# A change to a kernel

A Trainium2 kernel in raw Bass. Each change is traced through the code before it is run; then its result is given, and at the end why.

## The inputs

From the reference program:

~~~python
D_MODEL = 1024
BATCH = 1
SEQ = 256
DEPTH = 2
DEC_BATCH = 8
DEC_SEQ = 1
PAST_LEN = 2048
PAGE_SIZE = 128
MIX_WIDTH = D_MODEL
BRANCH = MIX_WIDTH // 4
S5_CH = 16
S5_GROUPS = BRANCH // S5_CH
S5_STATE = 64
HG_HEADS = 4
HG_DK = BRANCH // HG_HEADS
HG_DV = BRANCH // HG_HEADS
GLA_HEADS = 4
GLA_DK = BRANCH // (2 * GLA_HEADS)
GLA_DV = BRANCH // GLA_HEADS
GLA_LOWRANK = 16
GLA_TAU = 16.0
RET_HEADS = 4
RET_DK = BRANCH // (2 * RET_HEADS)
RET_DV = BRANCH // RET_HEADS
GATED_CHUNK = 16
RET_CHUNK = 64
ROPE_BASE = 10000.0
EPS = 1e-6
SPLIT_WIDTHS = (BRANCH, BRANCH,
                BRANCH, BRANCH, BRANCH, BRANCH,
                GLA_HEADS * GLA_DK, GLA_HEADS * GLA_DK, BRANCH, GLA_LOWRANK, BRANCH,
                RET_HEADS * RET_DK, RET_HEADS * RET_DK, BRANCH, BRANCH)
N_IN = sum(SPLIT_WIDTHS)
kernel_name = 'hybrid_s5_hgrn2_gla_retnet_step'
~~~

The reference program's inputs, by name, type and shape:

~~~text
x_prompt: float32 [1, 256, 1024]
x_sample: float32 [8, 1, 1024]
state_s5_re: float32 [2, 8, 16, 64]
state_s5_im: float32 [2, 8, 16, 64]
state_hgrn: float32 [2, 8, 4, 64, 64]
state_gla: float32 [2, 8, 4, 32, 64]
state_ret: float32 [2, 8, 4, 32, 64]
norm_w: float32 [2, 1024]
final_norm_w: float32 [1024]
w_in: float32 [2, 1024, 3088]
w_out: float32 [2, 1024, 1024]
s5_lam_re: float32 [2, 16, 64]
s5_lam_im: float32 [2, 16, 64]
s5_log_step: float32 [2, 16]
s5_b_re: float32 [2, 16, 64, 16]
s5_b_im: float32 [2, 16, 64, 16]
s5_c_re: float32 [2, 16, 16, 64]
s5_c_im: float32 [2, 16, 16, 64]
s5_d: float32 [2, 256]
s5_w_glu: float32 [2, 256, 256]
hgrn_lb_logits: float32 [2, 256]
hgrn_norm_w: float32 [2, 256]
gla_w_gate_up: float32 [2, 16, 128]
gla_b_gate: float32 [2, 128]
gla_norm_w: float32 [2, 256]
ret_norm_w: float32 [2, 256]
~~~

## The kernel

This version passes the check below. Parts that the changes do not touch are left out, as marked.

~~~python
from contextlib import ExitStack
from math import factorial
import numpy as np
import concourse.bass as bass
from concourse import mybir
F32 = mybir.dt.float32
I32 = mybir.dt.int32
ALU = mybir.AluOpType
ACT = mybir.ActivationFunctionType
P = 128
DEPTH = 2
D = 1024
KT = D // P
TP = 256
NS = 8
TT = TP + NS
NCH = 25
NZ = 8
NP = NCH - NZ
BL = 32
NB = TP // BL
NL = 5
SL = 4
SC = TP // SL
S5T = 8
NPW = SL + 1
KH = KT // 2
RING = 12
EPS = 1e-6
LN2_HI, LN2_LO = 0.693359375, -2.12194440e-4
# ... lines 31 to 39 stand in the diff
     DEPTH * S5T]).tolist()
_CW = [("m64", 2), ("m32", 4), ("m2", 2), ("gamma", 1), ("mult", NPW + SC),
       ("ident", P), ("rot", P),
       ("cos", TT), ("sin", TT), ("kdec", TP), ("decay", 4 * TP),
       ("pair", P), ("sel_a", P), ("sel_b", P), ("mean64", P), ("rev", P), ("eye64", 64)]
CST_PARTS = ("m64", "ident", "cos", "decay")
CW = {}
_at = 0
for _n, _w in _CW:
    CW[_n] = (_at, _at + _w)
    _at += _w
CN = _at
CST_AT = [CW[_n][0] for _n in CST_PARTS] + [CN]
def constants():
# ... lines 54 to 62 left out
    half = 16
    rot = np.zeros((P, P))
    for i in p:
        if i % 32 < half:
            rot[i + half, i] = -1.0
        else:
            rot[i - half, i] = 1.0
# ... lines 70 to 77 left out
    t["mult"] = np.tile(np.concatenate([np.arange(NPW), np.arange(SC)])[None, :], (P, 1))
    pos = np.arange(TT)
    pos = np.where(pos < TP, pos, 2048).astype(np.float32)
    inv = (np.float32(10000.0) ** (-np.arange(half, dtype=np.float32) / np.float32(half))).astype(np.float32)
    ang = (pos[None, :] * inv[p % 32 % half][:, None]).astype(np.float32).astype(np.float64)
# ... lines 83 to 95 left out
def build(nc, xt, w_in, w_out, par_d, s5m, w_glu, w_up, s5_in, hg_in, gla_in, ret_in, cst, msk,
          y_out, s5p_out, hgp_out, glap_out, retp_out, s5s_out, hgs_out, glas_out, rets_out):
    with ExitStack() as ctx:
        def sb(name, *shape, dt=F32):
            return ctx.enter_context(nc.sbuf_tensor(name, [P, *shape], dt))
        def sem(name):
            return ctx.enter_context(nc.semaphore(name))
        x = sb("x", KT, TT)
        wring = sb("wring", RING, KH, P)
# ... lines 105 to 121 left out
        lr_t, rstd = u[:, 0, :], u[:, 1, :]
# ... lines 123 to 143 left out
        ss = sb("ss", 4, NS, 64)
        f4 = sb("f4", 4, NS)
        k4 = sb("k4", 4, NS)
        qs_hg = sb("qs_hg", 2, NS, 2)
        qs_gr = sb("qs_gr", 2, NS, 4)
# ... lines 149 to 154 left out
        sincos = sb("sincos", 2, LS, NPW)
# ... lines 156 to 179 left out
        sv = [lev[:, 512 * i:512 * i + 512] for i in range(4)]
        NY = S5T * (NS + SC)
        yb, yt2 = lev[:, 3072:3072 + NY], lev[:, 3072 + NY:3072 + 2 * NY]
        yg = u
        wg = s5m_t[:, 0:2, :, :].rearrange("p a s c -> p (a s c)").rearrange("p (k m c) -> p k m c", k=2, m=2)
        wup = sb("wup", DEPTH, P)
        glu = rqm
        pr = [ctx.enter_context(nc.psum_tensor(f"pr{i}", [P, 512], F32)) for i in range(3)]
        wk = ctx.enter_context(nc.psum_tensor("wk", [P, 5, 512], F32))
        def c(name):
            return cs[:, CW[name][0]:CW[name][1]]
        x_in = [sem(f"x_in{i}") for i in range(2)]
# ... lines 192 to 198 stand in the diff
        s5s_used, s5f_ready, r2_used = (sem(n) for n in ("s5s_used", "s5f_ready", "r2_used"))
        ss_in = sem("ss_in")
        out_sem = sem("out_sem")
        sum_ready, diag_used = sem("sum_ready"), sem("diag_used")
        half_done = sem("half_done")
        ms_done, proj_done, lrup_done, s5v_done, diag_done, lvl_done, tr_done, kv_done = (
            sem(n) for n in ("ms_done", "proj_done", "lrup_done", "s5v_done", "diag_done", "lvl_done", "tr_done", "kv_done"))
        rot_done, rsc_done, y_done, vb_done, o_done, rst_done, so_done, glu_done = (
            sem(n) for n in ("rot_done", "rsc_done", "y_done", "vb_done", "o_done", "rst_done", "so_done", "glu_done"))
        mean_done, var_done, out_done, gtr_done, kt_done = (
            sem(n) for n in ("mean_done", "var_done", "out_done", "gtr_done", "kt_done"))
        act_step, sq_ready, rstd_ready, chunk_evac, l_ready, k3_ready, eb_ready, qh_ready, tr_evac = (
            sem(n) for n in ("act_step", "sq_ready", "rstd_ready", "chunk_evac", "l_ready", "k3_ready", "eb_ready", "qh_ready", "tr_evac"))
        gtr_evac, sin_ready, y_evac, tanh_ready, glu_tanh, osq_ready, ors_ready, lb_act, lb2_act = (
            sem(n) for n in ("gtr_evac", "sin_ready", "y_evac", "tanh_ready", "glu_tanh", "osq_ready", "ors_ready", "lb_act", "lb2_act"))
        dve_step, h_ready, t_ready, ls_ready, tree_ready, op_ready, lvl_used = (
            sem(n) for n in ("dve_step", "h_ready", "t_ready", "ls_ready", "tree_ready", "op_ready", "lvl_used"))
        lb_ready, ph_ready, tab_ready, tmat_ready, u_ready, s5v_used, s_ready, qk_ready = (
            sem(n) for n in ("lb_ready", "ph_ready", "tab_ready", "tmat_ready", "u_ready", "s5v_used", "s_ready", "qk_ready"))
        s3_ready, rqm_ready, attr_ready, kvb_ready, ss_ready, tin_ready, yg_ready, vb_used, ym_ready = (
            sem(n) for n in ("s3_ready", "rqm_ready", "attr_ready", "kvb_ready", "ss_ready", "tin_ready", "yg_ready", "vb_used", "ym_ready"))
        o_ready, mean_used, mix_ready, out_used, fin_ready, st_ready, lm_ready, zero_ready = (
            sem(n) for n in ("o_ready", "mean_used", "mix_ready", "out_used", "fin_ready", "st_ready", "lm_ready", "zero_ready"))
        pool_step, bb_ready, ca_ready, fs_ready, vd_ready, q4_ready, s5s_part, set_ready = (
            sem(n) for n in ("pool_step", "bb_ready", "ca_ready", "fs_ready", "vd_ready", "q4_ready", "s5s_part", "set_ready"))
        def chain(eng, steps):
            last = [None, {}]
            def step(ins, signal=None):
                s = signal if signal is not None else steps
                n = last[1].get(s.name, 0) + 1
                last[1][s.name] = n
                ins.then_inc(s, 1)
                last[0] = (s, n)
            def settle():
                eng.wait_ge(*last[0])
# ... lines 234 to 244 left out
        def ring_free(eng, layer, i):
            i -= 3
            if i < 0:
                layer, i = layer - 1, i + USES
            if layer < 0:
                return
            if i < NCH:
                eng.wait_ge(chunk_evac, layer * NCH + i + 1)
            elif i < NCH + 2:
                eng.wait_ge(mean_used, layer * 2 + i - NCH + 1)
            elif i < NCH + 8:
                t = i - NCH - 2
                eng.wait_ge(ors_ready, layer * 8 + t + (1 if t < 4 else 2))
            else:
                eng.wait_ge(out_used, layer * KT + i - NCH - 8 + 1)
        def half_used(eng, j):
# ... lines 261 to 263 left out
            if j % 2 == 0:
                eng.wait_ge(half_done, j // 2 + 1)
            elif i < NCH:
                eng.wait_ge(proj_done, before * NCH + i + 1)
# ... lines 268 to 271 left out
        def ring_bank(layer, i):
            return pr[(layer * USES + i) % 3]
        block = ctx.enter_context(nc.Block())
        @block.sync
        def _(sp):
            def const(i):
                part = slice(CST_AT[i], CST_AT[i + 1])
                sp.dma_start(cs[:, part], cst[:, part]).then_inc(cst_in[i], 16)
            for i in range(2):
                half = slice(KT // 2 * i, KT // 2 * (i + 1))
                sp.dma_start(x[:, half, :], xt[:, half, :]).then_inc(x_in[i], 16)
            use = 0
            def chunk(src):
                nonlocal use
                for half in (slice(0, KH), slice(KH, KT)):
                    half_used(sp, use - RING)
                    sp.dma_start(wring[:, use % RING, :, :], src[:, half]).then_inc(w_in_sem[use % RING], 16)
                    use += 1
            for layer in range(DEPTH):
# ... lines 291 to 297 stand in the diff
                    if layer == 0 and i == 5:
                        sp.dma_start(s5i[:, :, :, :, :], s5_in).then_inc(small_in, 16)
                        sp.dma_start(masks[:, :, :], msk).then_inc(small_in, 16)
                    if layer == 0 and i in (7, 9):
                        const(2 if i == 7 else 3)
                    if i == 11:
                        if layer:
                            sp.wait_ge(state_out, 16 * 8 * layer)
                            sp.wait_ge(so_done, layer)
                        sp.dma_start(ss[:, 0:2, :, :], hg_in[layer]).then_inc(ss_in, 16)
                        sp.dma_start(ss[:, 2, :, :], gla_in[layer]).then_inc(ss_in, 16)
                        sp.dma_start(ss[:, 3, :, :], ret_in[layer]).then_inc(ss_in, 16)
                    if i == NCH - 3:
                        sp.wait_ge(bb_ready, layer + 1)
                        sp.wait_ge(ca_ready, layer + 1)
                        sp.dma_start(wg, w_glu[layer]).then_inc(wg_in, 16)
                for i in range(KT):
                    chunk(w_out[layer, i])
                    if i == 3 and layer + 1 < DEPTH:
                        sp.wait_ge(glu_done, layer + 1)
                        sp.dma_start(s5m_t[:, :, :, :], s5m[layer + 1]).then_inc(s5m_in, 16)
                    if i == 4:
                        sp.wait_ge(s5f_ready, layer + 1)
                        sp.wait_ge(s3_ready, layer + 1)
                        sp.wait_ge(ss_ready, layer + 1)
                        sp.wait_ge(st_ready, layer + 1)
                    if i >= 4:
                        states = ((s5p_out[layer], s5f[:, :, :]), (s5s_out[layer], s5n[:, :, :, :]),
                                  (hgp_out[layer], s3[:, 0:2, NB, :]), (glap_out[layer], s3[:, 2, NB, :]),
                                  (retp_out[layer], retf[:, :]), (hgs_out[layer], ss[:, 0:2, :, :]),
                                  (glas_out[layer], ss[:, 2, :, :]), (rets_out[layer], ss[:, 3, :, :]))
                        for dst, src in states[2 * (i - 4):2 * (i - 4) + 2]:
                            sp.dma_start(dst, src).then_inc(state_out, 16)
            sp.wait_ge(state_out, 16 * 8 * DEPTH)
            for k in range(0, KT, 2):
                sp.wait_ge(fin_ready, k + 2)
                sp.dma_start(y_out[:, k:k + 2, :], h[:, k:k + 2, :]).then_inc(out_sem, 16)
            sp.wait_ge(out_sem, 16 * KT // 2)
        @block.tensor
        def _(pe):
            use = [0]
            def product(layer, i, done, operand):
                ring_free(pe, layer, i)
                act_in = h if done is proj_done else zs
                for half in range(2):
                    slot = use[0] % RING
                    pe.wait_ge(w_in_sem[slot], 16 * (use[0] // RING + 1))
                    use[0] += 1
                    for n in range(KH):
                        k = KH * half + n
                        if operand is not None:
                            part_ready(pe, operand, k)
                        mm = nc.tensor.matmul(ring_bank(layer, i)[:, 0:TT], wring[:, slot, n, :], act_in[:, k, :],
                                              start=(k == 0), stop=(k == KT - 1))
                    mm.then_inc(done if half else half_done, 1)
            def mean_square(n):
                if n:
                    pe.wait_ge(sum_ready, n)
                    nc.tensor.matmul(wk[:, 0, 0:TT], ones_d[:, :], h[:, 0, :], start=True, stop=False)
                    pe.wait_ge(sq_ready, n * KT + KT)
                    nc.tensor.matmul(wk[:, 0, 0:TT], ones_d[:, :], h[:, KT - 1, :], start=False, stop=True).then_inc(ms_done, 1)
                    return
                for k in range(KT):
                    pe.wait_ge(sq_ready, k + 1)
                    mm = nc.tensor.matmul(wk[:, 0, 0:TT], ones_d[:, :], h[:, k, :], start=(k == 0), stop=(k == KT - 1))
# ... lines 363 to 373 stand in the diff
                pe.wait_ge(attr_ready, layer + 1)
                for r in range(4):
                    for n in range(4):
                        src = (bb_re, bb_im)[r // 2][:, 4 * (r % 2) + n, :, :]
                        mm = nc.tensor.transpose(wk[:, r, P * n:P * n + P], src.rearrange("p j c -> p (j c)"), c("ident"))
                    mm.then_inc(gtr_done, 1)
            def s5_response(layer):
                pe.wait_ge(ca_ready, layer + 1)
                pe.wait_ge(tr_evac, layer * 6 + 6)
                for pair in range(S5T // 2):
                    for n, s in ((n, pair + 4 * half) for n in range(2) for half in range(2)):
                        b, ca = ((bb_re, ca_re), (bb_im, ca_im))[n]
                        mm = nc.tensor.matmul(wk[32 * (s // 4):32 * (s // 4) + 32, 4, P * (s % 4):P * (s % 4) + P], b[:, s, 0, :],
                                              ca[:, s, 0:SL, :].rearrange("p j c -> p (j c)"),
                                              start=(n == 0), stop=(n == 1))
                mm.then_inc(kt_done, 1)
            def s5_inputs(layer):
                pe.wait_ge(u_ready, layer + 1)
                pe.wait_ge(gtr_evac, layer * 4 + 4)
                for n in range(2):
                    for s in range(S5T):
                        a = (NS + SC) * (s % 4)
                        mm = nc.tensor.matmul(wk[:, 2 * n + s // 4, a:a + NS + SC], gtr[:, n, s, :], ub[:, s, 0:NS + SC],
                                              start=True, stop=True)
                mm.then_inc(s5v_done, 1)
            def s5_outputs(layer, n):
# ... lines 400 to 405 left out
                for s in range(4 * n, 4 * n + 4):
# ... lines 407 to 410 left out
                    mm = nc.tensor.matmul(dst, ca_im[:, s, 1:NPW, :].rearrange("p j c -> p (j c)"), si[:, s, :],
                                          start=False, stop=True)
                mm.then_inc(y_done, 1)
            def diagonal(layer):
# ... lines 415 to 420 left out
                for t in range(2):
                    mm = nc.tensor.matmul(wk[:, t, TP:2 * TP], c("pair")[64 * t:64 * t + 64, :], qk[64 * t:64 * t + 64, 2, 0:TP], start=True, stop=True)
                mm.then_inc(diag_done, 1)
            def level(layer, n):
                pe.wait_ge(op_ready, layer * (NL + 1) + n + 1)
                if n == 0:
                    pe.wait_ge(chunk_evac, layer * NCH + C_GK + 1)
# ... lines 428 to 430 left out
                groups = [slice(64 * r, 64 * r + 64) for r in range(2)]
                for blk in range(2):
                    S, T = slice(P * blk, P * blk + P), slice((64 >> n) * blk, (64 >> n) * blk + (64 >> n))
                    for t in range(2):
                        a = P * t + 64 * blk
                        for r, rows in enumerate(groups):
                            nc.tensor.matmul(wk[:, 2 * (n % 2) + r, a:a + 64], k3[rows, t, S], right[rows, t, T, :],
                                             start=True, stop=True)
                    for r, rows in enumerate(groups):
                        out = wk[:, 2 * (n % 2) + r, TP:2 * TP].rearrange("p (g b t) -> p g b t", g=2, b=2)[:, :, blk, :]
                        mm = nc.tensor.matmul(out, k3[rows, 2, S], right[rows, 2:4, T, :], start=True, stop=True)
                mm.then_inc(lvl_done, 1)
            def turn(layer, r, tiles):
# ... lines 444 to 448 left out
                for n, t in enumerate(tiles):
                    mm = nc.tensor.transpose(wk[:, 4, P * n:P * n + P], t, c("ident"))
                mm.then_inc(tr_done, 1)
            def block_states(layer):
# ... lines 453 to 456 left out
                for blk in range(2):
                    for t in range(2):
                        for j in range(4):
                            rows = slice(32 * j, 32 * j + 32)
                            for hh in range(2):
                                cols = slice(64 * hh, 64 * hh + 64)
                                nc.tensor.matmul(wk[cols, j, (3 * blk + t) * 64:(3 * blk + t) * 64 + 64],
                                                 ket[rows, blk, t, cols], vt[rows, blk, t, cols], start=True, stop=True)
                    for j in range(4):
                        rows = slice(32 * j, 32 * j + 32)
                        for hd in range(4):
                            mm = nc.tensor.matmul(wk[32 * hd:32 * hd + 32, j, (3 * blk + 2) * 64:(3 * blk + 2) * 64 + 64],
                                                  ket[rows, blk, 2, 32 * hd:32 * hd + 32],
                                                  vt[rows, blk, 2 + hd // 2, 64 * (hd % 2):64 * (hd % 2) + 64],
                                                  start=True, stop=True)
                mm.then_inc(kv_done, 1)
            def rotate(layer):
                pe.wait_ge(chunk_evac, layer * NCH + C_RK + 1)
                pe.wait_ge(lvl_used, layer * NL + NL)
                for n in range(2):
                    mm = nc.tensor.matmul(wk[:, 2 + n, 0:TT], c("rot"), r2[:, n, :], start=True, stop=True)
                mm.then_inc(rot_done, 1)
            def ret_scores(layer):
                pe.wait_ge(rqm_ready, layer + 1)
                pe.wait_ge(s3_ready, layer + 1)
                for hd in (0, 2, 1, 3):
                    rows = slice(64 * (hd // 2), 64 * (hd // 2) + 64)
                    nc.tensor.matmul(wk[:, hd, 0:TP], r2[rows, 1, 0:P], rqm[rows, hd % 2, 0:TP], start=True, stop=True)
                for hd in (0, 2, 1, 3):
                    rows = slice(64 * (hd // 2), 64 * (hd // 2) + 64)
                    mm = nc.tensor.matmul(wk[:, hd, TP:384], r2[rows, 1, P:TP], rqm[rows, hd % 2, P:TP], start=True, stop=True)
                mm.then_inc(rsc_done, 1)
            def sample_v(layer, n):
                pe.wait_ge(vd_ready, layer * 3 + n + 1)
                if n == 0:
                    pe.wait_ge(s5v_used, layer + 1)
                    for t in range(2):
                        mm = nc.tensor.matmul(wk[:, t, :], c("mean64"), vd[:, t, :], start=True, stop=True)
                else:
                    for t in range(2):
                        mm = nc.tensor.matmul(wk[:, 1 + n, :], c(("sel_a", "sel_b")[t]), vd[:, t, :],
                                              start=(t == 0), stop=(t == 1))
                mm.then_inc(vb_done, 1)
            def gated_outputs(layer, kind):
# ... lines 501 to 504 left out
                heads = [slice(0, 64), slice(64, 128)]
                for t in range(2):
                    vtile = 2 * kind + t
                    for blk in range(2):
                        for hh, rows in enumerate(heads):
                            nc.tensor.matmul(wk[rows, kind, TP * t + P * blk:TP * t + P * blk + P],
                                             vt[:, blk, vtile, rows],
                                             att[:, hh if kind == 0 else t, t if kind == 0 else 2 + hh, blk, :],
                                             start=(t == 0 and blk == 0), stop=False, skip_group_check=True)
                    for b in range(1, NB):
                        for hh, rows in enumerate(heads):
                            st = s3[:, t if kind == 0 else 2, b, :]
                            q = qh[:, 4 * kind + 2 * t + hh, BL * b:BL * b + BL]
                            mm = nc.tensor.matmul(wk[rows, kind, TP * t + BL * b:TP * t + BL * b + BL], st, q,
                                                  start=False, stop=(t == 1 and b == NB - 1), skip_group_check=True)
                mm.then_inc(o_done, 1)
            def ret_outputs(layer):
                heads = [slice(0, 64), slice(64, 128)]
                for t in range(2):
                    for hh, rows in enumerate(heads):
                        nc.tensor.matmul(wk[rows, 2, TP * t:TP * t + TP], vt[:, 0, 4 + t, rows], attr[:, 2 * t + hh, 0:TP],
                                         start=(t == 0), stop=False, skip_group_check=True)
                    for hh, rows in enumerate(heads):
                        mm = nc.tensor.matmul(wk[rows, 2, TP * t + P:TP * t + TP], vt[:, 1, 4 + t, rows],
                                              attr[:, 2 * t + hh, TP:384], start=False, stop=(t == 1), skip_group_check=True)
                mm.then_inc(o_done, 1)
                for blk in range(2):
                    mm = nc.tensor.matmul(wk[:, 3, 0:TP], krt[:, blk, :],
                                          vt[:, blk, 4:6, :].rearrange("p a c -> p (a c)"), start=(blk == 0), stop=(blk == 1))
                mm.then_inc(rst_done, 1)
            def sample_outputs(layer, part):
                pe.wait_ge(ss_ready, layer + 1)
# ... lines 537 to 551 stand in the diff
                pe.wait_ge(yg_ready, layer + 1)
                pe.wait_ge(wg_in, 16 * (layer + 1))
                pe.wait_ge(o_ready, layer * 4 + 2)
                for m in range(2):
                    for k in range(2):
                        mm = nc.tensor.matmul(wk[:, m, 0:TT], wg[:, k, m, :], yg[:, k, :],
                                              start=(k == 0), stop=(k == 1))
                mm.then_inc(glu_done, 1)
            def ret_means(layer):
                pe.wait_ge(o_ready, layer * 4 + 4)
                for t in range(2):
                    i = NCH + t
                    ring_free(pe, layer, i)
                    nc.tensor.matmul(ring_bank(layer, i)[:, 0:TT], c("mean64"), o[:, 4 + t, :], start=True, stop=True)\
                        .then_inc(mean_done, 1)
            def head_norms(layer):
                for t in range(6):
                    i = NCH + 2 + t
                    ring_free(pe, layer, i)
                    pe.wait_ge(osq_ready, layer * 2 + (1 if t < 4 else 2))
                    nc.tensor.matmul(ring_bank(layer, i)[:, 0:TT], c("mean64"), osq[:, t, :], start=True, stop=True)\
                        .then_inc(var_done, 1)
            def project_out(layer, m):
                product(layer, NCH + 8 + m, out_done, 2 * layer + 1 if m == 0 else None)
            pe.wait_ge(zero_ready, 1)
# ... lines 577 to 584 stand in the diff
                    if i == C_GV1:
                        if layer == 0:
                            pe.wait_ge(cst_in[1], 16)
                        pe.wait_ge(chunk_evac, layer * NCH + C_I1 + 1)
                        turn(layer, 0, [v[:, t, P * b:P * b + P] for b in range(2) for t in range(2)])
                    if i == C_RQ:
                        pe.wait_ge(chunk_evac, layer * NCH + C_GV1 + 1)
                        turn(layer, 1, [v[:, 2 + t, P * b:P * b + P] for b in range(2) for t in range(2)])
                    if i == C_RK:
                        pe.wait_ge(op_ready, (layer + 1) * (NL + 1))
                        turn(layer, 2, [k3[:, t, 0:P] for t in range(3)])
                        turn(layer, 3, [k3[:, t, P:TP] for t in range(3)])
# ... lines 597 to 626 left out
                project(layer, NCH - 1)
# ... lines 628 to 635 left out
        def _(act):
# ... lines 637 to 642 left out
            def rsqrt_of(src, dst, signal):
                step(fn(dst, src, ACT.Ln, bias=EPS))
# ... lines 645 to 657 left out
            def evac(layer, i, dst, scale=1.0):
                act.wait_ge(proj_done, layer * NCH + i + 1)
                m = dst.shape[0]
                step(fn(dst, ring_bank(layer, i)[0:m, 0:TT], ACT.Copy, scale=scale), chunk_evac)
# ... lines 662 to 717 left out
            def silu(layer, i):
                act.wait_ge(proj_done, layer * NCH + i + 1)
                step(fn(zs[:, i - NP, :], ring_bank(layer, i)[:, 0:TT], ACT.Silu), chunk_evac)
            def s5_evac(layer, n):
                act.wait_ge(y_done, layer * 2 + n + 1)
                step(fn(yb[:, NY // 2 * n:NY // 2 * n + NY // 2], wk[:, 4, 0:NY // 2], ACT.Copy), y_evac)
            act.dma_start(parm[:, :], par_d).then_inc(par_in, 16)
            act.dma_start(cs[:, 0:CST_AT[1]], cst[:, 0:CST_AT[1]]).then_inc(cst_in[0], 16)
            use_logs()
            for layer in range(DEPTH):
                norm(layer)
                if layer == 0:
# ... lines 730 to 737 stand in the diff
                keys(layer)
                evac(layer, C_Q1, q3[:, 1, :])
                evac(layer, C_GQ, q3[:, 2, :], 32 ** -0.5)
                decays(layer)
                evac(layer, C_GK, k3[:, 2, :])
                evac(layer, C_I0, v[:, 0, :])
                evac(layer, C_I1, v[:, 1, :])
                evac(layer, C_GV0, v[:, 2, :])
                evac(layer, C_GV1, v[:, 3, :])
                turned(layer, 0, vt[:, :, 0:2, :])
                evac(layer, C_RQ, r2[:, 0, :])
                turned(layer, 1, vt[:, :, 2:4, :])
                evac(layer, C_RK, r2[:, 1, :])
# ... lines 751 to 753 left out
                evac(layer, C_RV0, v[:, 4, :])
                evac(layer, C_RV1, v[:, 5, :])
                evac(layer, C_U0, u[:, 0, :])
                use_silu()
                turned(layer, 4, vt[:, :, 4:6, :])
                evac(layer, C_U1, u[:, 1, :])
                turned(layer, 5, krt[:, :, :])
                for i in range(NP, NCH):
# ... lines 762 to 767 left out
                    if i == NP + 1:
                        act.wait_ge(angles_ready, layer + 1)
# ... lines 770 to 774 left out
                for tiles in (range(0, 4), range(4, 6)):
                    for t in tiles:
                        act.wait_ge(var_done, layer * 6 + t + 1)
                        step(fn(rs[:, t, :], ring_bank(layer, NCH + 2 + t)[:, 0:TT], ACT.Ln, bias=EPS), ors_ready)
                    settle()
                    part = rs[:, tiles.start:tiles.stop, :]
                    step(fn(part, part, ACT.Exp, scale=-0.5), ors_ready)
            norm(DEPTH)
        @block.vector
        def _(dve):
            step, settle = chain(dve, dve_step)
            tt, ts, stt, cp = (nc.vector.tensor_tensor, nc.vector.tensor_scalar,
# ... lines 787 to 804 left out
            def accurate_exp(dst, src, tmp):
                r, k, q = tmp
                step(ts(r, src, -87.0, 88.0, ALU.max, ALU.min))
# ... lines 808 to 812 left out
                for part in (LN2_HI, LN2_LO):
                    step(stt(out=r, in0=k, scalar=-part, in1=r, op0=ALU.mult, op1=ALU.add))
# ... lines 815 to 825 left out
            def s5_phases():
                lr, li = par(Q_LR, LS), par(Q_LI, LS)
                accurate_exp(sw[:, 0, :], par(Q_LS, LS), [sw[:, n, :] for n in (1, 2, 3)])
                step(tt(sw[:, 1, :], lr, sw[:, 0, :], ALU.mult))
                step(tt(sw[:, 2, :], li, sw[:, 0, :], ALU.mult))
                settle()
                step(tt(mag[:, :, :], sw[:, 1, :].unsqueeze(2).to_broadcast([P, LS, NPW]),
                        c("mult")[:, 0:NPW].unsqueeze(1).to_broadcast([P, LS, NPW]), ALU.mult))
                settle()
                flat = mag[:, :, :].rearrange("p s m -> p (s m)")
                accurate_exp(flat, flat, [z[:, :, :].rearrange("p s m -> p (s m)") for z in (are, aim, mtmp)])
                step(ts(sw[:, 2, :], sw[:, 2, :], 1.0 / (2 * np.pi), None, ALU.mult))
                settle()
                step(ts(sw[:, 3, :], sw[:, 2, :], MAGIC, MAGIC, ALU.add, ALU.subtract))
                settle()
                step(tt(sw[:, 2, :], sw[:, 2, :], sw[:, 3, :], ALU.subtract))
                settle()
                step(ts(sw[:, 3, :], sw[:, 2, :], float(SL), None, ALU.mult))
                settle()
                step(ts(sw[:, 4, :], sw[:, 3, :], MAGIC, MAGIC, ALU.add, ALU.subtract))
                settle()
                step(tt(turn4[:, :], sw[:, 3, :], sw[:, 4, :], ALU.subtract))
                settle()
                s5_turns(sw[:, 2, :], c("mult")[:, 0:NPW], sinp, cosp, None)
# ... lines 850 to 855 stand in the diff
                settle()
                series = [(-1.0) ** (k // 2) / factorial(k) for k in range(19, 1, -2)]
                step(ts(q, x2, series[0], None, ALU.mult))
                for term in series[1:]:
                    settle()
                    step(stt(out=q, in0=q, scalar=term, in1=x2, op0=ALU.add, op1=ALU.mult))
                settle()
                step(stt(out=x1, in0=q, scalar=1.0, in1=x1, op0=ALU.add, op1=ALU.mult))
                settle()
            def s5_turns(turn, mult, dst_sin, dst_cos, signal):
                n, m = turn.free_size(), mult.free_size()
                t, r = (z[:, 0:n * m].rearrange("p (s m) -> p s m", s=n) for z in (turns, turnr))
# ... lines 868 to 877 left out
            def s5_chunk_angles(layer):
                if layer:
                    settle()
                s5_turns(turn4[:, S5T * layer:S5T * layer + S5T], c("mult")[:, NPW:], sinc, cosc, angles_ready)
# ... lines 882 to 912 left out
            def s5_c(layer, part):
                L = slice(S5T * layer, S5T * layer + S5T)
# ... lines 915 to 921 left out
                if part == 0:
# ... lines 923 to 932 left out
            def s5_b(layer, part):
                L = slice(S5T * layer, S5T * layer + S5T)
# ... lines 935 to 938 left out
                dst, first, second, op = ((bb_re, b_r, b_i, ALU.subtract), (bb_im, b_i, b_r, ALU.add))[part]
# ... lines 940 to 942 left out
                step(tt(dst, dst, bb_t, op), bb_ready if part else None)
            def s5_within(layer):
# ... lines 945 to 947 left out
                step(cp(m4[:, :, :], mag[:, S5T * layer:S5T * layer + S5T, SL:SL + 1].to_broadcast([P, S5T, SC])))
# ... lines 949 to 951 left out
                for q in range(4):
                    for half in range(2):
                        src = wk[32 * half:32 * half + 32, 4, :].rearrange("p (s m) -> p s m", s=4)[:, :, 0:32 * (q + 1)]
                        step(cp(qrt(tmat, q)[:, 4 * half:4 * half + 4, 32 * (3 - q):P], src))
# ... lines 956 to 959 left out
            def s5_relay(layer):
# ... lines 961 to 963 left out
                for a in range(4):
                    src = qrt(u, a)[:, :, 0:TP].rearrange("p t (k j) -> p t k j", j=SL)
                    for q in range(4):
                        dst = qrt(ub, q)[:, :, NS:NS + SC].rearrange("p (t s) k -> p t s k", t=2)[:, :, a, :]
                        step(cp(dst, src[:, :, :, 3 - q]))
                    for n, dst in enumerate((qrt(ub, 3)[:, :, NS + SC:], qrt(ub, 0)[:, :, 0:NS])):
                        step(cp(dst.rearrange("p (t s) k -> p t s k", t=2)[:, :, a, :], qrt(u, a)[:, :, TP:TT]),
# ... lines 971 to 1011 left out
            def gate(layer):
# ... lines 1013 to 1025 left out
                src = x3[:, :, 0:TP]
                for n in range(1, NL + 1):
                    pair = src.rearrange("p g (n w) -> p g n w", w=2)
                    src = block_decays(n)
                    step(tt(src, pair[:, :, :, 0], pair[:, :, :, 1], ALU.add), tree_ready if n == NL else None)
                    settle()
            def level_operands(layer, n):
                if n == 0:
                    dve.wait_ge(eb_ready, layer * 2 + 1)
                    dve.wait_ge(chunk_evac, layer * NCH + C_GQ + 1)
# ... lines 1036 to 1048 left out
                for g in range(2):
                    part = slice(2 * g, 2 * g + 2)
                    left = dec[:, 2:3, :, 0:1] if g else dec[:, 0:2, :, 0:1]
                    step(tt(q[:, part, :, 1, :], q[:, part, :, 1, :], left.to_broadcast([P, 2, TP // (2 * h), h]), ALU.mult),
                         op_ready if g else None)
            def level_scores(layer, n):
# ... lines 1055 to 1059 left out
                for g in range(2):
                    part = slice((TP >> n) * g, (TP >> n) * g + (TP >> n))
                    step(nc.vector.copy_predicated(out[:, :, part], mk, data[:, :, part]), lvl_used if g else None)
# ... lines 1063 to 1068 left out
            def carry(layer):
# ... lines 1070 to 1074 left out
                for b in range(NB):
# ... lines 1076 to 1081 left out
                    else:
                        step(cp(s3[:, :, 1, :], kv))
# ... lines 1084 to 1101 left out
            def sample_states(layer):
# ... lines 1103 to 1116 left out
                fl = ss[:, :, :, :].rearrange("p a b c -> p (a b c)")
                step(tt(fl, fl, kvb, ALU.add), ss_ready)
            def gather_outputs(layer):
                dve.wait_ge(vd_ready, layer * 3 + 3)
                for kind in range(3):
                    dve.wait_ge(o_done, layer * 3 + kind + 1)
                    dst, src = o[:, 2 * kind:2 * kind + 2, 0:TP], wk[:, kind, :].rearrange("p (t n) -> p t n", t=2)
                    step(tt(dst, src, dst, ALU.add) if kind < 2 else cp(dst, src), o_ready)
                dve.wait_ge(rst_done, layer + 1)
                if layer:
                    dve.wait_ge(state_out, 16 * 8 * layer)
                for hd in range(4):
                    step(cp(qrt(retf, hd), qrt(wk, hd)[:, 3, 64 * hd:64 * hd + 64]), st_ready if hd == 3 else None)
# ... lines 1130 to 1138 stand in the diff
                step(tt(yt2, yb, yb, ALU.mult))
                settle()
                step(ts(yt2, yt2, GELU_A, 1.0, ALU.mult, ALU.add))
                settle()
                step(tt(yt2, yt2, yb, ALU.mult), tin_ready)
            def s5_back(layer):
                dve.wait_ge(tanh_ready, layer + 1)
                step(stt(out=yb, in0=yt2, scalar=1.0, in1=yb, op0=ALU.add, op1=ALU.mult))
                settle()
                yv = yb.rearrange("p (t s k) -> p t s k", t=2, s=4)
                for a in range(4):
                    for j in range(4):
# ... lines 1151 to 1160 left out
            def center(layer):
                for t in range(2):
                    dve.wait_ge(mean_done, layer * 2 + t + 1)
                    step(tt(o[:, 4 + t, :], o[:, 4 + t, :], ring_bank(layer, NCH + t)[:, 0:TT], ALU.subtract), mean_used)
            def square_outputs(layer, part):
                settle()
                step(tt(osq[:, part, :], o[:, part, :], o[:, part, :], ALU.mult), osq_ready)
# ... lines 1168 to 1177 left out
                        settle()
                    step(tt(zs[:, 2 + t, :], zs[:, 2 + t, :], rs[:, t, :], ALU.mult), mix_ready)
            def residual(layer, m):
                dve.wait_ge(out_done, layer * KT + m + 1)
                step(tt(x[:, m, :], x[:, m, :], ring_bank(layer, NCH + 8 + m)[:, 0:TT], ALU.add), out_used)
            def sum_squares(layer, m):
                dve.wait_ge(sq_ready, (layer + 1) * KT + m + 1)
                settle()
                step(tt(h[:, 0, :], h[:, 0, :], h[:, m, :], ALU.add), sum_ready if m == KT - 2 else None)
            step(nc.vector.memset(ones_d[:, :], 1.0 / D), zero_ready)
            step(nc.vector.memset(sr[:, :, 0:1], 0.0))
            step(nc.vector.memset(si[:, :, 0:1], 0.0))
# ... lines 1190 to 1200 stand in the diff
                s5_c(layer, 0)
                if layer:
                    s5_c(layer, 1)
                gate(layer)
                dve.wait_ge(k3_ready, layer + 1)
                level_operands(layer, 0)
                dve.wait_ge(chunk_evac, layer * NCH + C_GK + 1)
                step(stt(out=qk[:, 0:2, 0:TP], in0=q3[:, 0:2, 0:TP], scalar=64.0, in1=k3[:, 0:2, 0:TP], op0=ALU.mult, op1=ALU.mult))
                step(tt(qk[:, 2, 0:TP], q3[:, 2, 0:TP], k3[:, 2, 0:TP], ALU.mult), qk_ready)
                if layer == 0:
                    dve.wait_ge(small_in, 32)
                for n in range(NL):
# ... lines 1213 to 1230 left out
                square_outputs(layer, slice(0, 4))
                head_gates(layer, range(0, 4))
                center(layer)
                square_outputs(layer, slice(4, 6))
# ... lines 1235 to 1245 left out
        def _(pool):
            step, settle = chain(pool, pool_step)
            tt, cp = nc.gpsimd.tensor_tensor, nc.gpsimd.tensor_copy
            def s5_samples(layer):
                L = slice(S5T * layer, S5T * layer + S5T)
# ... lines 1251 to 1262 left out
                step(cp(sr[:, :, SC:], s_r))
                step(cp(si[:, :, SC:], s_i))
# ... lines 1265 to 1267 left out
            def sample_v(layer, n):
                pool.wait_ge(chunk_evac, layer * NCH + (C_I1, C_GV1, C_RV1)[n] + 1)
# ... lines 1270 to 1279 left out
            def sample_gates(layer):
                pool.wait_ge(eb_ready, layer * 2 + 1)
                pool.wait_ge(rqm_ready, layer + 1)
                pool.wait_ge(ss_in, 48 * (layer + 1))
                step(cp(f4[:, 0:3, :], eb[:, :, TP:TT]))
                step(cp(f4[:, 3, :], c("gamma").to_broadcast([P, NS])))
                step(cp(k4[:, 0:3, :], k3[:, :, TP:TT]))
                step(nc.gpsimd.tensor_scalar(k4[:, 3, :], r2[:, 1, TP:TT], 32 ** -0.5, None, ALU.mult))
                for t in range(2):
                    step(tt(qs_hg[:, t, :, :], q3[:, t, TP:TT].unsqueeze(2).to_broadcast([P, NS, 2]),
                            c("m64").unsqueeze(1).to_broadcast([P, NS, 2]), ALU.mult))
                step(tt(qs_gr[:, 0, :, :], q3[:, 2, TP:TT].unsqueeze(2).to_broadcast([P, NS, 4]),
                        c("m32").unsqueeze(1).to_broadcast([P, NS, 4]), ALU.mult))
                step(tt(qs_gr[:, 1, :, :], r2[:, 0, TP:TT].unsqueeze(2).to_broadcast([P, NS, 4]),
                        c("m32").unsqueeze(1).to_broadcast([P, NS, 4]), ALU.mult), q4_ready)
                settle()
# ... lines 1296 to 1301 stand in the diff
            for layer in range(DEPTH):
                if layer == 0:
                    for n in range(2):
                        pool.wait_ge(cst_in[n], 16)
                    pool.wait_ge(tab_ready, 1)
                s5_samples(layer)
                sample_gates(layer)
                for n in range(4):
                    decay_sample_state(layer, n)
                for n in range(3):
                    sample_v(layer, n)
_OUTS = [("y", (P, KT, TT)), ("s5p", (DEPTH, P, 2, S5T)), ("hgp", (DEPTH, P, 2, 64)), ("glap", (DEPTH, P, 64)),
         ("retp", (DEPTH, P, 64)), ("s5s", (DEPTH, P, 2, S5T, NS)), ("hgs", (DEPTH, P, 2, NS, 64)),
         ("glas", (DEPTH, P, NS, 64)), ("rets", (DEPTH, P, NS, 64))]
def layouts(d):
# ... lines 1317 to 1323 left out
    for i, col in enumerate(CHUNKS):
        n = 16 if i == C_LR else P
# ... lines 1326 to 1335 left out
    step = np.repeat(f["s5_log_step"][:, :, None], 64, 2)
# ... lines 1337 to 1347 left out
    out["w_up"] = f["gla_w_gate_up"].transpose(1, 0, 2)
# ... lines 1349 to 1377 left out
~~~

## The check

Each version is built for the chip and then run in the instruction-level simulator with its race detector on. The run must end, and the outputs must be finite and agree with the reference within bounds. A version can fail by a data race, a semaphore race, a deadlock, NaN or inf, wrong values, a read of memory that it has not written, or a refusal by the build. The simulator fills memory that was never written with NaN and refuses most reads of bytes that still belong to an earlier tile.

## Change 1, to the kernel above

~~~diff
--- before.py
+++ after.py
@@ -31,9 +31,9 @@
 MAGIC = 12582912.0
 TWO_PI = 6.283185
 GELU_A, GELU_C = 0.044715, 0.7978845608028654
-(C_LR, C_F0, C_F1, C_Q0, C_Q1, C_GQ, C_GK, C_I0, C_I1, C_GV0, C_GV1,
+(C_F0, C_LR, C_F1, C_Q0, C_Q1, C_GQ, C_GK, C_I0, C_I1, C_GV0, C_GV1,
  C_RQ, C_RK, C_RV0, C_RV1, C_U0, C_U1) = range(NP)
-CHUNKS = [2048, 768, 896, 512, 640, 1536, 1664, 1024, 1152, 1792, 1920, 2320, 2448, 2576, 2704, 0, 128,
+CHUNKS = [768, 2048, 896, 512, 640, 1536, 1664, 1024, 1152, 1792, 1920, 2320, 2448, 2576, 2704, 0, 128,
           256, 384, 1280, 1408, 2064, 2192, 2832, 2960]
 (Q_NORM, Q_FINAL, Q_LOGIT, Q_GLAB, Q_HEADG, Q_S5D, Q_LR, Q_LI, Q_LS, Q_END) = np.cumsum(
     [0, DEPTH * KT, KT, DEPTH * 2, DEPTH, DEPTH * 6, DEPTH * S5T, DEPTH * S5T, DEPTH * S5T,
@@ -192,7 +192,7 @@
         par_in, small_in = sem("par_in"), sem("small_in")
         cst_in = [sem(f"cst_in{i}") for i in range(4)]
         w_in_sem = [sem(f"w_slot{i}") for i in range(RING)]
-        wup_in, angles_ready = sem("wup_in"), sem("angles_ready")
+        wup_in, wup_zero, angles_ready = sem("wup_in"), sem("wup_zero"), sem("angles_ready")
         wg_in = sem("wg_in")
         s5m_in = sem("s5m_in")
         state_out = sem("state_out")
@@ -291,7 +291,9 @@
                 for i in range(NCH):
                     chunk(w_in[layer, i])
                     if layer == 0 and i == 1:
-                        sp.dma_start(wup[0:16, :, :], w_up).then_inc(wup_in, 16)
+                        sp.wait_ge(wup_zero, 1)
+                        for q in range(4):
+                            sp.dma_start(wup[32 * q:32 * q + 16, :, :], w_up).then_inc(wup_in, 16)
                         sp.dma_start(s5m_t[:, :, :, :], s5m[0]).then_inc(s5m_in, 16)
                     if layer == 0 and i == 3:
                         const(1)
@@ -363,11 +365,21 @@
                 mm.then_inc(ms_done, 1)
             def project(layer, i):
                 product(layer, i, proj_done, 2 * layer if i == 0 else None)
+            def project_low_rank(layer):
+                ring_free(pe, layer, C_LR)
+                for half in range(2):
+                    slot = use[0] % RING
+                    pe.wait_ge(w_in_sem[slot], 16 * (use[0] // RING + 1))
+                    use[0] += 1
+                    for n in range(KH):
+                        mm = nc.tensor.matmul(ring_bank(layer, C_LR)[32 * n:32 * n + 32, 0:TT], wring[:, slot, n, 0:32],
+                                              h[:, KH * half + n, :], start=(half == 0), stop=(half == 1))
+                    mm.then_inc(proj_done if half else half_done, 1)
             def low_rank(layer):
                 pe.wait_ge(chunk_evac, layer * NCH + C_LR + 1)
                 if layer == 0:
-                    pe.wait_ge(wup_in, 16)
-                nc.tensor.matmul(wk[:, 1, 0:TT], wup[0:16, layer, :], lr_t[0:16, :], start=True, stop=True)\
+                    pe.wait_ge(wup_in, 16 * 4)
+                nc.tensor.matmul(wk[:, 1, 0:TT], wup[:, layer, :], lr_t, start=True, stop=True)\
                     .then_inc(lrup_done, 1)
             def s5_turn(layer):
                 pe.wait_ge(bb_ready, layer + 1)
@@ -537,15 +549,16 @@
                 pe.wait_ge(q4_ready, layer + 1)
                 pe.wait_ge(y_evac, layer * 2 + 2)
                 if part == 0:
-                    for t in range(2):
-                        for b in range(NS):
-                            a = 2 * (NS * t + b)
-                            nc.tensor.matmul(wk[0:64, 4, a:a + 2], ss[:, t, b, :], qs_hg[:, t, b, :], start=True, stop=True)
+                    for b in range(NS):
+                        for t in range(2):
+                            a = 2 * b
+                            nc.tensor.matmul(wk[64 * t:64 * t + 64, 4, a:a + 2], ss[:, t, b, :], qs_hg[:, t, b, :],
+                                             start=True, stop=True)
                 else:
-                    for n in range(2):
-                        for b in range(NS):
-                            a = 32 + 4 * (NS * n + b)
-                            mm = nc.tensor.matmul(wk[0:64, 4, a:a + 4], ss[:, 2 + n, b, :], qs_gr[:, n, b, :],
+                    for b in range(NS):
+                        for n in range(2):
+                            a = 2 * NS + 4 * b
+                            mm = nc.tensor.matmul(wk[64 * n:64 * n + 64, 4, a:a + 4], ss[:, 2 + n, b, :], qs_gr[:, n, b, :],
                                                   start=True, stop=True)
                     mm.then_inc(so_done, 1)
             def glu_gate(layer):
@@ -577,8 +590,11 @@
             for layer in range(DEPTH):
                 mean_square(layer)
                 for i in range(NCH - 1):
-                    project(layer, i)
-                    if i == C_F0:
+                    if i == C_LR:
+                        project_low_rank(layer)
+                    else:
+                        project(layer, i)
+                    if i == C_F1:
                         low_rank(layer)
                     if C_I0 <= i < C_I0 + NL:
                         level(layer, i - C_I0)
@@ -730,8 +746,8 @@
                     act.wait_ge(par_in, 16)
                     act.wait_ge(cst_in[0], 16)
                     lower_bounds()
-                evac(layer, C_LR, lr_t[0:16, :])
                 evac(layer, C_F0, x3[:, 0, :])
+                evac(layer, C_LR, lr_t)
                 evac(layer, C_F1, x3[:, 1, :])
                 gate_logs(layer)
                 evac(layer, C_Q0, q3[:, 0, :])
@@ -850,6 +866,7 @@
             def accurate_sines():
                 x1 = sincos[:, :, :, :].rearrange("p a s m -> p (a s m)")
                 x2, q = (z[:, 0:x1.free_size()] for z in (turns, turnr))
+                settle()
                 step(ts(x1, x1, 2 * np.pi, None, ALU.mult))
                 settle()
                 step(tt(x2, x1, x1, ALU.mult))
@@ -1130,9 +1147,10 @@
                 dve.wait_ge(so_done, layer + 1)
                 for hh in range(2):
                     rows = slice(64 * hh, 64 * hh + 64)
-                    step(cp(o[rows, 0:2, TP:TT], wk[0:64, 4, 0:32].rearrange("p (t b h) -> p t b h", t=2, h=2)[:, :, :, hh]))
                     for n in range(2):
-                        src = wk[0:64, 4, 32 + 32 * n:64 + 32 * n].rearrange("p (b t h) -> p t b h", t=2, h=2)[:, :, :, hh]
+                        part = slice(64 * n, 64 * n + 64)
+                        step(cp(o[rows, n, TP:TT], wk[part, 4, 0:2 * NS].rearrange("p (b h) -> p b h", h=2)[:, :, hh]))
+                        src = wk[part, 4, 2 * NS:6 * NS].rearrange("p (b t h) -> p t b h", t=2, h=2)[:, :, :, hh]
                         step(cp(o[rows, 2 + 2 * n:4 + 2 * n, TP:TT], src), o_ready if hh and n else None)
             def s5_gelu(layer):
                 dve.wait_ge(y_evac, layer * 2 + 2)
@@ -1190,11 +1208,11 @@
             settle()
             dve.wait_ge(par_in, 16)
             dve.wait_ge(cst_in[0], 16)
-            s5_phases()
             for layer in range(DEPTH):
                 scale_x(layer, Q_NORM + layer * KT, h_ready)
                 if layer == 0:
                     lower_bounds()
+                    s5_phases()
                     accurate_sines()
                     s5_coefficients()
                     dve.wait_ge(set_ready, 1)
@@ -1296,6 +1314,7 @@
             def decay_sample_state(layer, n):
                 step(tt(ss[:, n, :, :], ss[:, n, :, :], f4[:, n, :].unsqueeze(2).to_broadcast([P, NS, 64]), ALU.mult),
                      fs_ready if n == 3 else None)
+            step(nc.gpsimd.memset(wup[:, :, :], 0.0), wup_zero)
             step(nc.gpsimd.memset(att[:, :, :, :, :], 0.0))
             step(nc.gpsimd.memset(ub[:, :, :], 0.0))
             step(nc.gpsimd.memset(tmat[:, :, :], 0.0), set_ready)
~~~

### Trace

1. Hunks in order.
 - Constants: C_F0 becomes 0 and C_LR becomes 1; CHUNKS swaps 768 and 2048.
 - New semaphore `wup_zero`.
 - SP: waits `wup_zero`, then four DMAs into `wup[32q:32q+16]`, `wup_in` to 64.
 - PE: `project_low_rank` writes four 32-row groups of a ring bank; `low_rank` contracts 128 rows into `wk[:, 1]`.
 - PE `sample_outputs`: `wk` bank 4, rows 64t or 64n, columns 0:16 and 16:48.
 - PE loop: branch on C_LR; `low_rank` after C_F1.
 - ACT: evacuation order F0, LR, F1, with LR into all of `lr_t`.
 - DVE: `settle()` in `accurate_sines`; new reads of bank 4; `s5_phases` moved after `lower_bounds`.
 - Pool: memset of `wup` first.

2. Does the renumbering agree on every queue? `chunk(w_in[layer, i])` follows CHUNKS, so column 768 (F0) is index 0 and 2048 (LR) is index 1. PE issues 0, 1, 2. ACT's `evac` waits `proj_done` at layer*25+1, +2, +3 in that same order, so `chunk_evac` counts remain positional. `layouts` tests `i == C_LR` by name. The counts agree.

3. Does the low-rank projection lose the wait for `h`? `project(layer, 0)` passes operand `2 * layer` and calls `part_ready` for k=0..7. It precedes index 1 on PE, so all eight tiles of `h` have been awaited.

4. Weight slots. At layer 0, index 0 takes uses 0 and 1; index 1 takes 2 and 3. Each half waits `w_in_sem[slot]` for 16. At layer 1, `use[0]` continues, since both functions add one per half. Half 0 increments `half_done`, half 1 `proj_done`, on the n=3 matmul, as `product` does once per half. The Trainium skill's "TensorE: Matmul & The Clock Gate" states that matmuls complete in program order, so n=3 finishing covers n=0..2. `half_used` keeps its meaning.

5. Accumulation. Half 0: n=0 opens rows 0:32, n=1 rows 32:64, n=2 rows 64:96, n=3 rows 96:128, each `start=True`. Half 1 adds with `start=False, stop=True`. Could the n=1 start clear n=0's bits? "PSUM — Partial Sum Buffer" says the clear covers the bank times only the quadrants written, and groups in different quadrants of one bank are independent. Each group is exactly one quadrant. Does the check object to interleaved open groups without `skip_group_check`? `s5_response` interleaves rows 0:32 and 32:64 of bank 4 in the same manner, n=0 opening both before n=1 closes them, and the version before the change passes the check with it. Output starts 0/32/64/96 are legal column tiles; `block_states` already uses 96.

6. Arithmetic. Quadrant n holds the partials of k=n and k=n+4. `wup` has the 16 rows repeated at 32q and zeros at 32q+16..31. The 128-row contraction therefore sums the four partials, giving the old product. Columns 16:32 of the LR weight tile feed rows 32q+16..31; the padding in `layouts` is left out, but any finite value there meets a zero. Those columns were already multiplied in the full-width old product, so their bytes are supplied by the DMA of the whole tile.

7. Is `wup` written before PE reads it? Pool `memset(wup...)` increments `wup_zero` to 1; SP waits 1 before issuing four disjoint DMAs; each adds 16. PE waits `16 * 4`, the total of all increments ever made, so no subset can meet it. Pool's memset is its first instruction and waits on nothing. The SP wait cannot form a cycle. Layer 1 reads the same constant buffer.

8. `lr_t` is `u[:, 0, :]`, and 128 rows rather than 16 are now overwritten. Could layer 1's evac hit a live layer 0 reader of rows 16:128? `yg = u`, read in `glu_gate` by full-partition matmuls. Those and the vector consumers precede the layer 0 residual and the layer 1 `h_ready`, on which `proj_done` for LR depends. A full-partition reader also covers rows 0:16, so its order was already required. `evac` reads ring rows 0:128, all written in step 5.
 Within a layer, C_U0 overwrites `u[:, 0, :]` long after `low_rank`; the body of `gate_logs`, which must consume `wk` bank 1, is left out, but its place before Q0's evac is unchanged.

9. Does `low_rank` after C_F1 deadlock? It waits `chunk_evac` 2, requiring proj 0 and 1 and ACT's two evacs. ACT then evacuates F1 from `proj_done` 3, already issued. `gate_logs` follows, and the matmul is then available. Index 3 needs only the index 0 evacuation. No cycle results.

10. `sample_outputs`. Hg, b=0: t=0 writes rows 0:64 columns 0:2, t=1 rows 64:128 columns 0:2; b=7 ends at column 16. Gr: b=0 starts at 16, b=7 ends at 48. Regions are disjoint within each row half. Every matmul starts and stops alone, so a cleared bit changes no data. The last mm (b=7, n=1) carries `so_done`.
 Reader: `wk[part, 4, 0:16]` as (b h), selecting hh, gives [64, 8] into `o[rows, n, TP:TT]`, the old t=n element. `wk[part, 4, 16:48]` as (b t h) gives [64, 2, 8] into `o[rows, 2+2n:4+2n]`. Shapes and indices match. One PSUM input at partition 64 writing at 0 or 64 remains 64 rows on legal starts.

11. Are rows 64:128 of bank 4 free then? The function waits `y_evac` layer*2+2; `s5_evac` reads full-partition `wk[:, 4, 0:NY//2]`, so the upper half was evacuated with the lower. The next reuse must follow the `o_ready` copy, whose last instruction (hh=1, n=1) is still the last on DVE. The exact wait in `turn` is left out; the full-partition transposes there needed it for rows 0:64 already.

12. Moved `s5_phases`. Its printed steps signal nobody outside, so neither ACT's norm nor PE lacks an increment. It reads `par` and `c("mult")`, guarded by `par_in` and `cst_in[0]` earlier on DVE. Does its scratch collide with `h` after `scale_x`? `turns`/`turnr` were already used after `scale_x` by `accurate_sines`. The allocations of `are`, `aim`, `mag`, `sw` and the tail of `lower_bounds` are left out; no printed line shows a shared buffer.
 `accurate_sines` now follows `s5_turns` directly: it reads `sincos` and overwrites `turns`. "VectorE: DVE Perf Modes" warns that DRAIN does not make a same-engine read-after-write safe. The new `settle()` waits on the last step's semaphore count before the first multiply, closing this.

13. Weighing. The riskiest new accesses are the 128-row `wup` read, closed by `pe.wait_ge(wup_in, 16 * 4)` behind `wup_zero`, and the four interleaved quadrant groups, closed by the per-quadrant clear. The residual doubt is hidden scratch sharing between `lower_bounds` and `s5_phases`. No printed line produces a fault; the forecast is a pass.

Verdict before the run: it passes the check (chance of passing: 87 in 100).

### Result

The version passed the check. It also gave the right result on a Trainium2 chip.

## Why change 1 passed

A near version failed with a data race:

~~~text
RaceCondition: Single-core race (core 0)
READ(sincos) without proper synchronization with prior op WRITE(sincos) which is DVE instruction #63, but this READ is only synchronized with DVE instructions through #62.
Prior Instruction I-2462 : DVE TensorTensor wait:S[dve_step]>=52 out=[dt.float32@sincos_set+80:[[160, 128], [1, 80]]] in=[dt.float32@lev_set+3072:[[4224, 128], [1, 80]], dt.float32@lev_set+3584:[[4224, 128], [1, 80]]] op=AluOpType.subtract  update:S[dve_step]++1
[cut]
~~~

From that version to this one:

~~~diff
--- before.py
+++ after.py
@@ -867,4 +867,5 @@
                 x1 = sincos[:, :, :, :].rearrange("p a s m -> p (a s m)")
                 x2, q = (z[:, 0:x1.free_size()] for z in (turns, turnr))
+                settle()
                 step(ts(x1, x1, 2 * np.pi, None, ALU.mult))
                 settle()
~~~

The place that could most easily break is the moved `s5_phases()`. It now runs directly before `accurate_sines()`, and its last call, `s5_turns(..., sinp, cosp, None)`, leaves its results in `sincos`. The first multiply of `accurate_sines`, `step(ts(x1, x1, 2 * np.pi, None, ALU.mult))`, reads all of `sincos`. The added `settle()` waits for the count of the last step, so that write is complete before the read.

The near version differs only by lacking that line. Its message names DVE instruction #63, a subtract writing 80 elements at `sincos_set+80`, and says the READ is ordered only through #62. The message cuts off before naming the reader, which is likely this multiply.

Before the change, `scale_x` and `lower_bounds()` stood between the two calls. Their waits likely covered #63, but their bodies are left out.

The rule comes from the message (the simulator demands a wait or an explicit drain for this READ even though the WRITE is on DVE's own queue) and from the Trainium skill's "VectorE: DVE Perf Modes": DRAIN does not make a same-engine read-after-write safe. This version also gave the right result on the chip; the near version on a chip is not run.

The low-rank quadrants hold because a `start=True` matmul clears bits only in the quadrants it writes, and `wup` is zeroed before its four DMAs.

The trace in hindsight. Step 12 decided it: it noticed that `accurate_sines` now directly follows `s5_turns` and closed the read of `sincos` with the new `settle()`, exactly the line whose absence raced. Step 13 named the `wup` read and the quadrant groups as riskiest, while the near run failed at step 12's place.

Steps 6, 8, 9, 11 and 12 rested partly on left-out lines: the padding in `layouts`, the consumers of `u`, `gate_logs`, the wait in `turn`, and the scratch of `lower_bounds`. The pass settles for the simulator the doubts about scratch sharing and about four open groups without `skip_group_check`; the chip run gave right values too.

To carry over. When a block on VectorE is moved to stand directly before a reader of its output, check that a wait on its last write's semaphore count precedes that read, because the instructions formerly between them may have carried the only such wait.
